# A change to a kernel

A Trainium2 kernel in raw Bass. Each change is traced through the code before it is run; then its result is given, and at the end why.

## The inputs

From the reference program:

~~~python
D_MODEL = 1024
BATCH = 1
SEQ = 2048
DEPTH = 1
POOL_WIDTH = 256
POOL_GROUPS = 4
POOL_WINDOWS = (2, 4, 8, 16)
POOL_GROUP_DIM = POOL_WIDTH // POOL_GROUPS
HGRN_HEADS = 4
HGRN_DK = 64
HGRN_DV = 64
HGRN_WIDTH = HGRN_HEADS * HGRN_DV
HGRN_CHUNK = 64
MIN_F = 1e-20
CONV_WIDTH = 256
CONV_K = 3
DIFF_HEADS = 4
DIFF_DH = 64
DIFF_WIDTH = DIFF_HEADS * 2 * DIFF_DH
Q_BLOCK = 128
N_BRANCH = 4
EPS = 1e-6
NEG = -1e30
IN_SPLITS = (
    POOL_WIDTH, POOL_WIDTH,
    HGRN_HEADS * HGRN_DK, HGRN_HEADS * HGRN_DK, HGRN_WIDTH, HGRN_WIDTH,
    CONV_WIDTH, CONV_WIDTH, CONV_WIDTH, CONV_WIDTH,
    DIFF_WIDTH, DIFF_WIDTH, DIFF_WIDTH, DIFF_WIDTH,
    N_BRANCH * D_MODEL,
)
D_IN = sum(IN_SPLITS)
IN_OFFSETS = tuple(int(v) for v in np.cumsum(IN_SPLITS)[:-1])
kernel_name = "hybrid_pool_hgrn2_conv_diffattn_block"
_drawn_inputs = setup_inputs
def setup_inputs(seed: int = 0) -> dict:
    key = jax.random.key(seed)
    ks = jax.random.split(key, 20)
    def nrm(k, shape, s):
        return jax.random.normal(k, shape, jnp.float32) * s
    D = D_MODEL
    return {
        "x": nrm(ks[0], (BATCH, SEQ, D), 1.0),
        "c": nrm(ks[1], (BATCH, D), 1.0),
        "w_ada": nrm(ks[2], (DEPTH, D, 3 * D), 0.5 * D ** -0.5),
        "b_ada": nrm(ks[3], (DEPTH, 3 * D), 0.02),
        "g_pre": 1.0 + nrm(ks[4], (DEPTH, D), 0.1),
        "g_post": 1.0 + nrm(ks[5], (DEPTH, D), 0.1),
        "w_in": nrm(ks[6], (DEPTH, D, D_IN), D ** -0.5),
        "pool_w": nrm(ks[7], (DEPTH, POOL_GROUPS, POOL_GROUP_DIM, POOL_GROUP_DIM), POOL_GROUP_DIM ** -0.5),
        "pool_scale": 1.0 + nrm(ks[8], (DEPTH, POOL_WIDTH), 0.1),
        "hgrn_lb": nrm(ks[9], (DEPTH, HGRN_HEADS * HGRN_DK), 1.0),
        "hgrn_norm": 1.0 + nrm(ks[10], (DEPTH, HGRN_DV), 0.1),
        "conv_w": nrm(ks[11], (DEPTH, CONV_K, CONV_WIDTH), CONV_K ** -0.5),
        "diff_lam": nrm(ks[12], (DEPTH, 4, DIFF_DH), 0.1),
        "diff_norm": 1.0 + nrm(ks[13], (DEPTH, 2 * DIFF_DH), 0.1),
        "w_merge_pool": nrm(ks[14], (DEPTH, POOL_WIDTH, D), POOL_WIDTH ** -0.5),
        "w_merge_hgrn": nrm(ks[15], (DEPTH, HGRN_WIDTH, D), HGRN_WIDTH ** -0.5),
        "w_merge_conv": nrm(ks[16], (DEPTH, CONV_WIDTH, D), CONV_WIDTH ** -0.5),
        "w_merge_diff": nrm(ks[17], (DEPTH, DIFF_WIDTH, D), DIFF_WIDTH ** -0.5),
        "w_out": nrm(ks[18], (DEPTH, D, D), D ** -0.5),
    }
def setup_inputs(seed=0):
    import zlib
    import numpy as np
    out = dict(_drawn_inputs(seed))
    spreads = {}
    factors = {'pool_scale': 4.326, 'hgrn_norm': 3.684, 'diff_lam': 8.0, 'diff_norm': 4.211}
    for name, (base, spread) in spreads.items():
        noise = np.random.default_rng([zlib.crc32(name.encode()), seed]).standard_normal(out[name].shape)
        drawn = base * np.exp(spread * noise) if base else spread * noise
        out[name] = __import__('jax').numpy.asarray(drawn.astype(out[name].dtype))
    for name, factor in factors.items():
        out[name] = (out[name] * factor).astype(out[name].dtype)
    return out
~~~

## The kernel

This version passes the check below. Parts that the changes do not touch are left out, as marked.

~~~python
import numpy as np
import concourse.bass as bass
from concourse import mybir
from contextlib import ExitStack
F32 = mybir.dt.float32
F32R = mybir.dt.float32r
U8 = mybir.dt.uint8
ACT = mybir.ActivationFunctionType
ALU = mybir.AluOpType
AX = mybir.AxisListType
P = 128
D = 1024
T = 2048
KD = D // P
KH = KD // 2
TG = 512
# ... lines 17 to 19 left out
MIX_TILES = 36
GATE_TILES = D_IN // P - MIX_TILES
LOCAL_TILES = 20
# ... lines 23 to 33 left out
HALVES = 2
TH = T // HALVES
PAIR_COLS = (24, 20, 28, 30, 32, 34, 26, 22) + (4, 6, 8, 0, 2, 10, 12, 14, 16, 18) + tuple(range(36, 68, 2))
NU = len(PAIR_COLS)
UNITS = HALVES * NU
PER = 7
PRODUCTS = PER * UNITS
REMADE = range(2, 6)
# ... lines 42 to 56 stand in the diff
def column(u):
    return PAIR_COLS[u % NU]
def made(n):
    return n < KEPT or n // PER - NU in REMADE
def stored(n):
    return n < KEPT and n // PER not in REMADE
# ... lines 63 to 67 left out
    return sum(stored(m) or not made(m) for m in range(n % RING, n, RING))
def kind(u):
    col = column(u)
    if col >= MIX_TILES or col < LOCAL_TILES:
        return "plain"
    return {20: "q", 24: "k", 28: "v", 32: "gate"}[col - col % 4]
def where(u, b):
    return column(u) + b // 2, TH * (u // NU) + TG * (b in (1, 2))
class Counts:
    def __init__(self):
        self.o_free, self.hb_free, self.index = {}, {}, {}
        self.low_index, self.turn_index = {}, {}
        o, hb, last = [0] * 4, [0] * 2, [None] * 4
# ... lines 81 to 87 stand in the diff
                    self.index[u, b] = p
                    self.hb_free[p] = hb[p % 2], low
                if what in ("plain", "gate", "k", "q"):
                    o[b] += 16
                    last[b] = ("stored", o[b])
# ... lines 93 to 110 left out
def trunk(nc, x, c, w_ada, b_ada, g_pre, g_post, w_in, consts, diff_lam, diff_norm, hgrn_lb, hgrn_norm, conv_w, pool_w, pool_scale,
          hT, wS, post_d, qB, kT, vT, gS, pT, gT, yT, w_merge, wmP):
    with ExitStack() as ctx:
        def sem(name):
            return ctx.enter_context(nc.semaphore(name))
        def tensors(stack, tag):
            return lambda name, shape, dt=F32: stack.enter_context(nc.sbuf_tensor(tag + name, shape, dt))
# ... lines 118 to 128 stand in the diff
        w_both = [sb(f"w_both{j}", [P, 2, KH, P], F32R) for j in range(RING)]
        w_hi, w_lo = [b[:, 0, :, :] for b in w_both], [b[:, 1, :, :] for b in w_both]
# ... lines 131 to 133 left out
        S = sb("S", [P, 2, P])
# ... lines 135 to 143 left out
        gb = [ctx.enter_context(nc.psum_tensor(f"gb{j}", [P, TG], F32)) for j in range(2)]
        with ExitStack() as first:
            sb, ps = tensors(first, "A_"), banks(first, "A_")
            x_all = sb("x_all", [P, 8, D])
            ada_acc = sb("ada_acc", [P, 2 * D])
            h11, h21 = sb("h11", [P, KH, TG]), sb("h21", [P, KH, TG])
            square = sb("square", [P, D])
            col_rows = sb("col_rows", [4 * KD, P])
            c_sig, c_act = sb("c_sig", [P, KD]), sb("c_act", [P, KD])
            g_col, b_col = sb("g_col", [P, KD]), sb("b_col", [P, 2 * KD])
            mod, sc1, gs = sb("mod", [P, 2 * KD]), sb("sc1", [P, KD]), sb("gs", [P, KD])
# ... lines 155 to 158 left out
            all_ones, ones = sb("all_ones", [P, P]), sb("ones", [P, 1])
            tp = [ps(f"tp{j}", [P, TG]) for j in range(5)]
            vb = ps("vb", [P, KH, P])
            tp.append(vb[:, :, :].rearrange("p k t -> p (k t)"))
            turned_cols = gb[1][:, COLS:COLS + 4 * KD]
# ... lines 164 to 171 stand in the diff
            sb, ps = tensors(second, "C_"), banks(second, "C_")
            PROBS = 6
            prob = [sb(f"prob{j}", [P, 2, TG]) for j in range(PROBS)]
            at = [sb(f"at{j}", [P, 4, P]) for j in range(2)]
            ks = sb("ks", [P, 2, T], F32R)
            v_tok = sb("v_tok", [P, NT, P])
            QT = 3
# ... lines 179 to 194 left out
        with ExitStack() as third:
# ... lines 196 to 206 left out
            X, QX = sb("X", [P, 2, NL, P]), sb("QX", [P, 2, NL, P])
# ... lines 208 to 226 left out
        s_made, whi, wlo = sem("s_made"), sem("w_hi_ready"), sem("w_lo_ready")
        w_kept = [sem(f"w_kept{j}") for j in range(RING)]
        product_done, copied, summed = sem("product_done"), sem("copied"), sem("summed")
        o_stored, hb_stored = [sem(f"o_stored{b}") for b in range(4)], [sem(f"hb_stored{j}") for j in range(2)]
        out_hi, out_lo, turned_v, copied_v = sem("out_hi"), sem("out_lo"), sem("turned_v"), sem("copied_v")
        h_hi_ready, h_lo_ready = sem("h_hi_ready"), sem("h_lo_ready")
        stage_loaded = [sem(f"stage_loaded{j}") for j in range(STAGES)]
        dchain, achain, pchain = sem("dchain"), sem("achain"), sem("pchain")
# ... lines 235 to 261 left out
        ada_in, ada_used, mod_summed = [sem_a(f"ada_in{j}") for j in range(KD)], sem_a("ada_used"), sem_a("mod_summed")
        mod_ready = sem_a("mod_ready")
        x_in = [sem_a(f"x_in{t}") for t in range(8)]
        squared, rooted, inverted, xn_ready = (sem_a(n) for n in ("squared", "rooted", "inverted", "xn_ready"))
        turned, h_by_v, h_by_a = sem_a("turned"), sem_a("h_by_vector"), sem_a("h_by_scalar")
        t1_made, t2_made, t3_made, t4_made = (sem_a(n) for n in ("t1_made", "t2_made", "t3_made", "t4_made"))
        h11_stored, h21_stored, h_stored = sem_a("h11_stored"), sem_a("h21_stored"), sem_a("h_stored")
# ... lines 269 to 271 left out
        def evicted(half, q):
# ... lines 273 to 286 stand in the diff
            return h_lo_ready, hi_count(half, j, kk)
# ... lines 288 to 290 left out
        ada_v = w_ada.rearrange("a (k p) n -> p (a k) n", p=P)
# ... lines 292 to 305 left out
        for half, (at0, span) in enumerate(ATTENTION):
# ... lines 307 to 312 left out
        def piece(half, s, lag=0):
# ... lines 314 to 342 left out
        def _(sp):
# ... lines 344 to 349 left out
            def load_w2(u):
                v = in_order(u)
                if v >= 2:
                    sp.wait_ge(wlo, PER * (v - 1))
                sp.dma_start(w2[v % 2][:, :, :], w_v[:, KH:KD, column(u) * P:(column(u) + 2) * P]).then_inc(w2_loaded[v % 2], 16)
            def output_made(u, b):
# ... lines 356 to 362 stand in the diff
                to = pT[col, :, t:t + TG] if col < LOCAL_TILES else gT[(col - MIX_TILES) % KD, t // TG, :, (col - MIX_TILES) // KD, :]
                sp.dma_start(to, o[b][:, :]).then_inc(o_stored[b], 16)
            def store_split(u, b):
                col, t = where(u, b)
                x = COUNTS.index[u, b] % 2
# ... lines 368 to 373 left out
                else:
                    to = qB[col - 20, t // P:t // P + 4].rearrange("b l m d t -> l (m d) b t")
# ... lines 376 to 389 left out
            def unit_of(half, col):
                return half * NU + PAIR_COLS.index(col - col % 2)
            def load_x(half, t):
# ... lines 393 to 399 stand in the diff
                else:
                    sp.wait_ge(mod_summed, 2)
                sp.dma_start(row_in, ada_v[:, k, 2 * D:3 * D]).then_inc(row_loaded, 16)
            def split_done(half, j, kk):
                sp.wait_ge(h_hi_ready, hi_count(half, j, kk))
                sp.wait_ge(*lo_count(half, j, kk))
# ... lines 406 to 538 left out
            sp.dma_start(col_rows[KD:3 * KD, :], b_ada[:, 0:2 * D].rearrange("a (k p) -> (a k) p", p=P)).then_inc(first_in, 16)
            sp.dma_start(col_rows[3 * KD:4 * KD, :], g_pre.rearrange("a (k p) -> (a k) p", p=P)).then_inc(first_in, 16)
# ... lines 541 to 559 stand in the diff
                         diff_lam.rearrange("a l d -> a (l d)").to_broadcast([P, 4 * DH])).then_inc(consts_in, 16)
# ... lines 561 to 567 left out
            sp.dma_start(pool_sc[:, :], pool_scale.rearrange("a (n p) -> p (a n)", p=P), allow_slow_non_contiguous=True).then_inc(consts_in, 16)
# ... lines 569 to 575 stand in the diff
                u, j = divmod(n, PER)
                if stored(n + LEAD - 1):
                    store_weights(n + LEAD - 1)
                if j == 1 and made(PER * (u + 1)):
# ... lines 580 to 589 stand in the diff
                        split_done(0, jj, 1)
                if PREP <= n < PREP + 8:
                    load_x(1, n - PREP)
                for kk in range(2):
                    if n == PREP + 14 + kk:
                        sp.wait_ge(*evicted(1, 2 * kk + 1))
# ... lines 596 to 672 left out
            sp.sem_clear(packed)
# ... lines 674 to 685 stand in the diff
        def _(pool):
            tt = nc.gpsimd.tensor_tensor
            chain = [0]
            def link(ins):
                chain[0] += 1
                ins.then_inc(pchain, 1)
# ... lines 692 to 698 stand in the diff
                pool.wait_ge(s_made, 4 * u + 1)
                tt(w1[:, :, P:2 * P], w1[:, :, P:2 * P], w2[u % 2][:, :, P:2 * P], ALU.add).then_inc(s_made, 1)
            def sum_s2(u):
                pool.wait_ge(s_made, 4 * u + 2)
# ... lines 703 to 710 stand in the diff
                    pool.wait_ge(cf_ready, i + 1)
# ... lines 712 to 792 left out
        def _(act):
            a = nc.scalar.activation
            chain = [0]
            def link(ins):
                chain[0] += 1
# ... lines 798 to 804 stand in the diff
                    if ring_uses(n):
                        act.wait_ge(w_kept[n % RING], 16 * ring_uses(n))
# ... lines 807 to 813 left out
            def load_weights(n):
                act.wait_ge(product_done, n - RING + 1)
                if stored(n - RING):
                    act.wait_ge(w_kept[n % RING], 16 * ring_uses(n))
                act.dma_start(w_both[n % RING][:, :, :, :].bitcast(F32).rearrange("p l k c -> p (l k c)"), wS[n - KEPT]).then_inc(w_kept[n % RING], 16)
            def output_free(u, b):
                if COUNTS.o_free[u, b] is not None:
# ... lines 821 to 839 stand in the diff
                    act.wait_ge(hb_stored[COUNTS.index[u, b] % 2], stored)
                if low:
                    act.wait_ge(out_lo, low)
            def out_high(u, b):
                x = COUNTS.index[u, b] % 2
# ... lines 845 to 851 left out
            def copy_v(u, b):
# ... lines 853 to 855 left out
                a(hb[x][:, :], vb[:, :, :].rearrange("p b e -> p (b e)"), ACT.Copy).then_inc(copied_v, 1)
            def root_x(half, t):
# ... lines 858 to 860 left out
                act.wait_ge(squared, y + 1)
# ... lines 862 to 875 stand in the diff
            def high_change(j, kk):
                if kk == 0:
                    act.wait_ge(product_done, PER * (NU - 1) + j + 1)
                act.wait_ge(stage_loaded[(2 * j + kk) % STAGES], 16 * ((2 * j + kk) // STAGES + 1))
                a(parts(h_hi[j], kk), stage[(2 * j + kk) % STAGES], ACT.Copy).then_inc(h_hi_ready, 1)
# ... lines 881 to 968 left out
            def tokens(i):
# ... lines 970 to 972 left out
                a(tok[:, :, :], b6[:, :, :], ACT.Copy).then_inc(tok_ready, 1)
            act.wait_ge(cols_turned, 1)
            a(c_sig[:, :], turned_cols[:, 0:KD], ACT.Sigmoid).then_inc(c_ready, 1)
# ... lines 976 to 1018 stand in the diff
                                copy_v(v, b)
# ... lines 1020 to 1088 left out
        def _(dve):
            tt, ts, stt = nc.vector.tensor_tensor, nc.vector.tensor_scalar, nc.vector.scalar_tensor_tensor
# ... lines 1091 to 1095 left out
            def low(n):
# ... lines 1097 to 1109 stand in the diff
                    dve.wait_ge(o_stored[b] if what == "stored" else turned_v, value)
            def out_low(u, b):
                x = COUNTS.index[u, b] % 2
                dve.wait_ge(out_hi, COUNTS.low_index[u, b] + 1)
                if kind(u) == "gate":
# ... lines 1115 to 1120 left out
            def norm_x(half, t):
                y = 8 * half + t
                dve.wait_ge(rooted, y + 1)
                nc.vector.reciprocal(rstd_x[:, y:y + 1], rt[:, y:y + 1]).then_inc(inverted, 1)
                dve.wait_ge(inverted, y + 1)
# ... lines 1126 to 1152 stand in the diff
                else:
                    dve.wait_ge(*lo_count(0, 1, 1))
                tt(parts(h21, kk), parts(h21, kk), parts(t2, kk), ALU.subtract).then_inc(t4_made, 1)
            def low_h(j, kk, half, src):
                dve.wait_ge(h_hi_ready, hi_count(half, j, kk))
                tt(parts(h_lo[j], kk), src, parts(h_hi[j], kk).bitcast(F32), ALU.subtract).then_inc(h_lo_ready, 1)
# ... lines 1159 to 1313 left out
            def finish(i):
# ... lines 1315 to 1320 left out
                stt(yh[:, :, :], rs[:, :, :], norm_h[:, :], sgate[i % 2][:, :, :], ALU.mult, ALU.mult).then_inc(fin_done, 1)
# ... lines 1322 to 1324 left out
            link(tt(c_act[:, :], turned_cols[:, 0:KD], c_sig[:, :], ALU.mult))
# ... lines 1326 to 1343 stand in the diff
                dve.wait_ge(mod_summed, m + 1)
# ... lines 1345 to 1396 stand in the diff
                    lv = lam_in[:, :, :].rearrange("p (a b) d -> p a b d", b=2)
                    link(tt(lam_p[:, :, :], lv[:, :, 0, :], lv[:, :, 1, :], ALU.mult))
                    nc.vector.tensor_reduce(lam_s[:, :], lam_p[:, :, :], AX.X, ALU.add).then_inc(lam_summed, 1)
                    tt(lb_x[:, :], lb_x[:, :], lb_x[:, :], ALU.subtract).then_inc(lb_sub, 1)
                    link(ts(norm_d[:, :], norm_d[:, :], 1.0 - LAM_INIT, None, ALU.mult))
# ... lines 1402 to 1496 left out
        def _(pe):
# ... lines 1498 to 1513 stand in the diff
                    else:
                        pe.wait_ge(w_kept[n % RING], 16 * (ring_uses(n) + 1))
# ... lines 1516 to 1522 stand in the diff
                    mm(to, hi[:, k, :], h_lo[j][:, k, :], start=False, stop=False, skip_group_check=True)
                    last = mm(to, lo[:, k, :], h_hi[j][:, k, :], start=False, stop=(k == KH - 1), skip_group_check=True)
                if part:
                    last.then_inc(product_done, 1)
            def turn_x(half, q):
                g, k = divmod(q, 8)
                pe.wait_ge(xn_ready, 8 * half + 4 * g + 4)
                if last_in_bank(half, q):
                    pe.wait_ge(*evicted(*last_in_bank(half, q)))
# ... lines 1532 to 1544 stand in the diff
                pe.wait_ge(row_used, KD)
                pe.wait_ge(*evicted(1, 15))
                pe.wait_ge(*evicted(1, 11))
                for half in range(2):
                    last = mm(tp[half][:, :], all_ones[:, :], row[:, half * TG:(half + 1) * TG], start=True, stop=True)
                last.then_inc(row_summed, 1)
            def output_made(u, b):
# ... lines 1552 to 1558 stand in the diff
                    pe.wait_ge(copied_v, v_turns[0])
# ... lines 1560 to 1563 left out
                for y in range(4):
                    last = nc.tensor.transpose(vb[:, y, :], o[b][:, y * P:(y + 1) * P], ident[:, :])
                last.then_inc(turned_v, 1)
                v_turns[0] += 1
            def scores(z):
# ... lines 1569 to 1576 left out
                for m in range(2):
# ... lines 1578 to 1580 left out
                    bank = sc[q % 3]
                    mm(bank[:, 0:w], qt[i % QT][:, 0, m, :], ks[:, m, p * TG:p * TG + w], start=True, stop=False)
                    last = mm(bank[:, 0:w], qt[i % QT][:, 1, m, :], ks[:, m, p * TG:p * TG + w], start=False, stop=True)
                    if z == begin[i]:
                        last = mm(bank[:, w - P:w], ident_r[:, :], causal_r[:, :], start=False, stop=True,
                                  skip_group_check=True)
# ... lines 1587 to 1628 left out
            def rounds(i, r):
# ... lines 1630 to 1639 left out
                for y in range(4):
                    level = 4 * (r % 2) + y
                    for h in range(2):
# ... lines 1643 to 1646 left out
                        else:
                            last = mm(score[r % 2][:, h, y, :], k_s[i % 2][rows_h, t, :], q_s[i % 2][rows_h, t, :], start=True, stop=True)
                last.then_inc(r_done, 1)
            def outputs(i):
# ... lines 1651 to 1659 left out
                for t in range(2):
                    mm(b6[:, t, :], S[:, t, :], qe[:, t, :], start=True, stop=False, skip_group_check=True)
                    for h in range(2):
                        mm(b6[64 * h:64 * h + 64, t, :], tok[:, t, 64 * h:64 * h + 64], AT[:, t, h, :], start=False, stop=True,
                           skip_group_check=True)
                for t in range(2):
                    mm(b6[:, 2 + t, :], pool_bd[:, t, :], win[:, t, :], start=True, stop=True, skip_group_check=True)
                for t in range(2):
                    last = mm(b7[:, t, :], tok[:, 2 + t, :], tok[:, t, :], start=True, stop=True)
# ... lines 1669 to 1673 left out
            def transposes(i):
# ... lines 1675 to 1678 left out
                for t in range(2):
                    nc.tensor.transpose(b6[:, t, :], in3[i % 2][:, 4 + t, :], ident[:, :])
                    last = nc.tensor.transpose(b6[:, 2 + t, :], kt[:, t, :], ident[:, :])
# ... lines 1682 to 1693 stand in the diff
                        product(n, part)
                    if (n, part) in att_at:
# ... lines 1696 to 1707 stand in the diff
                if n == PREP + 28:
# ... lines 1709 to 1722 left out
def merge_and_output(nc, x, wmP, w_out, gT, yT, post_d, out):
    with ExitStack() as ctx:
        def sb(name, shape, dt=F32):
            return ctx.enter_context(nc.sbuf_tensor("D_" + name, shape, dt))
        def sem(name):
            return ctx.enter_context(nc.semaphore("D_" + name))
        GB = 4
# ... lines 1730 to 1740 left out
        gate = [sb(f"gate{j}", [P, 4, TG]) for j in range(GB)]
# ... lines 1742 to 1870 left out
            def low(n, d):
                dve.wait_ge(m_hi_ready, n + 1)
                tt(m_lo[:, d, :], gate[d % GB][:, 0, :], m_hi[:, d, :].bitcast(F32), ALU.subtract).then_inc(m_lo_ready, 1)
# ... lines 1874 to 2048 left out
def hybrid_trunk(nc, A, consts, out):
    pT = nc.dram_tensor("pT_scratch", [LOCAL_TILES, P, T], F32).ap()
    gT = nc.dram_tensor("gT_scratch", [KD, NG, P, GATE_TILES // KD, TG], F32).ap()
    yT = nc.dram_tensor("yT_scratch", [NG, P, YC, TG], F32).ap()
    qB = nc.dram_tensor("qB_scratch", [HEADS, NT, 2, 2, DH, P], F32).ap()
# ... lines 2054 to 2056 left out
    wS = nc.dram_tensor("wS_scratch", [KEPT, P, 2 * KH * P], F32).ap()
# ... lines 2058 to 2081 left out
~~~

## The check

Each version is built for the chip and then run in the instruction-level simulator with its race detector on. The run must end, and the outputs must be finite and agree with the reference within bounds. A version can fail by a data race, a semaphore race, a deadlock, NaN or inf, wrong values, a read of memory that it has not written, or a refusal by the build. The simulator fills memory that was never written with NaN and refuses most reads of bytes that still belong to an earlier tile. The race detector takes semaphore waits and drains, with what follows from them, as order. Queue order serves between TensorE's matmuls and transposes, except in the row-tile case below; on another engine it does not order a compute instruction's write after an earlier compute instruction's read, whatever the distance. It also counts as data races, when nothing orders them, two engines on one PSUM bank and 32-partition quadrant, reads included; two matmuls from different row tiles of one tiling mode into one bank and quadrant; and two Pool instructions in which different Q7 cores both read or both write the same 16 partitions, the cores being counted from each operand's start partition. A wait on an engine's compute instruction covers its earlier compute instructions. Most reads of SBUF or PSUM bytes last written under another tensor's name are refused, padding included.

## Change 1, to the kernel above

~~~diff
--- before.py
+++ after.py
@@ -42,15 +42,39 @@
 KEPT = PER * NU
 SLOTS = PRODUCTS + 10
 LEAD, RING = 3, 4
-FIRST_ORDER = (0, 1, 2, 3, 5, 4, 6)
-TURN_BANK = ((0, 1, 2, 3, 4, 5, 0, 1, 2, 3, 2, 3, 4, 0, 1, 2), tuple(q % 5 for q in range(16)))
-WHOLE = 4
+FIRST_ORDER = (0, 3, 2, 5, 1, 4, 6)
+TURN_ORDER = ((0, 1, 2, 3, 8, 9, 10, 11, 4, 5, 6, 7, 12, 13, 14, 15), tuple(range(16)))
+TURN_BANK = ((0, 1, 2, 3, 2, 3, 4, 5, 4, 5, 0, 1, 0, 1, 0, 1), tuple(q % 5 for q in range(16)))
 COLS = 64
-ADA_GROUPS = (((4, 5), (6, 7)), ((4, 5, 6), (7,)))
-EVICT_V = ((4, 5), (0, 1, 2, 3, 8, 9, 10, 11))
-EVICT_A = ((0, 1, 2, 3, 8, 9, 10, 11, 6, 7, 12, 13, 14, 15), (4, 5, 6, 7, 12, 13, 14, 15))
+ADA_GROUPS = ((0, 1), (2, 3), (4, 5, 6), (7,))
+EVICT_V = ((1, 3, 9, 11, 13, 15), (0, 1, 2, 3, 8, 9, 10, 11))
+EVICT_A = ((0, 2, 8, 10, 12, 14, 4, 5, 6, 7), (4, 5, 6, 7, 12, 13, 14, 15))
 OUT_SLOT = {0: 3, 2: 6, 1: 7, 3: 8}
+FIRST_OUT = {0: 5, 1: 6, 2: 7, 3: 8}
 COPIED, SUMMED = (0, 2, 3, 6), (1, 4, 5)
+SUM_OF = {0: 1, 2: 4, 1: 5}
+def job(n):
+    u, j = divmod(n, PER)
+    return (u, FIRST_ORDER[j]) if u == 0 else (u, j)
+def place(u, j):
+    return FIRST_ORDER.index(j) if u == 0 else j
+def bank(n):
+    u, j = job(n)
+    return j % 2 if u == 0 else n % 2
+def bank_before(n):
+    same = [m for m in range(max(0, n - PER), n) if bank(m) == bank(n)]
+    return same[-1] if same else None
+def copied_at(u, j):
+    return 4 * u + 1 + sum(place(u, i) < place(u, j) for i in COPIED)
+def summed_at(u, j):
+    return 3 * u + 1 + sum(place(u, i) < place(u, j) for i in SUMMED)
+def out_slots(u):
+    return FIRST_OUT if u == 0 else OUT_SLOT
+def out_unit(n, b):
+    for u in (0, (n - OUT_SLOT[b]) // PER):
+        if 0 <= u < UNITS and PER * u + out_slots(u)[b] == n:
+            return u
+    return None
 ATTENTION = ((50, 60), (284, 71))
 BEGIN = (40, 270)
 MIX_BASE = [130 + 12 * i for i in range(8)] + [372 + 25 * i // 2 for i in range(8)]
@@ -81,7 +105,7 @@
         self.o_total, self.hb_total, self.low_total = {}, {}, {}
         p = low = turned = 0
         for u in range(UNITS):
-            for b in OUT_SLOT:
+            for b in out_slots(u):
                 self.o_free[u, b] = last[b]
                 what = kind(u)
                 if what != "plain":
@@ -118,11 +142,11 @@
         def banks(stack, tag):
             return lambda name, shape: stack.enter_context(nc.psum_tensor(tag + name, shape, F32))
         sb = tensors(ctx, "")
-        h_hi, h_lo = [sb("h_hi0", [P, KH, TG], F32R)], [sb("h_lo0", [P, KH, TG], F32R)]
+        h_hi, h_lo = ({j: sb(f"{name}{j}", [P, KH, TG], F32R) for j in FIRST_ORDER[0:2]} for name in ("h_hi", "h_lo"))
         with ExitStack() as zero:
             ada = [zero.enter_context(nc.sbuf_tensor(f"A_ada{k}", [P, 2 * D], F32)) for k in range(KD)]
-        h_hi += [sb(f"h_hi{j}", [P, KH, TG], F32R) for j in range(1, PER)]
-        h_lo += [sb(f"h_lo{j}", [P, KH, TG], F32R) for j in range(1, PER)]
+        for j in FIRST_ORDER[2:]:
+            h_hi[j], h_lo[j] = sb(f"h_hi{j}", [P, KH, TG], F32R), sb(f"h_lo{j}", [P, KH, TG], F32R)
         w1 = sb("w1", [P, KH, 2 * P])
         w2 = [sb(f"w2_{j}", [P, KH, 2 * P]) for j in range(2)]
         s2, s3 = sb("s2", [P, KH, P]), sb("s3", [P, KH, P])
@@ -164,8 +188,9 @@
             xt = [x_all[:, t, :] for t in range(8)]
             quarter = lambda ap: ap.rearrange("p (k t) -> p k t", t=TG)
             two = lambda a: quarter(x_all[:, a:a + 2, :].rearrange("p a n -> p (a n)"))
-            h12, h22, t2 = two(0), two(2), two(4)
-            operand = (h11, h21, t2, h11, h12, h22, h21)
+            h22, t2 = two(2), two(4)
+            quarters = ((h11, two(0), h21, h22), (h11, h21, two(0), h22))
+            operand = [(a, b, t2, a, c, d, b) for a, b, c, d in quarters]
             row_in, row = ada_acc[:, 0:D], ada_acc[:, D:2 * D]
             rows = [x_all[:, 6 + t, :] for t in range(2)]
         with ExitStack() as second:
@@ -273,14 +298,19 @@
             if q in EVICT_V[half]:
                 return h_by_v, half * len(EVICT_V[0]) + EVICT_V[half].index(q) + 1
             return h_by_a, half * len(EVICT_A[0]) + EVICT_A[half].index(q) + 1
-        def rows_of_h(q):
-            return (h11, h21, h12, h22)[q // 4][:, q % 4, :]
+        def rows_of_h(half, q):
+            return quarters[half][q // 4][:, q % 4, :]
+        def turned_at(half, q):
+            return 16 * half + TURN_ORDER[half].index(q) + 1
         def last_in_bank(half, q):
-            turns = [(m, r) for m in range(half + 1) for r in range(q if m == half else 16)]
+            turns = [(m, r) for m in range(half + 1) for r in TURN_ORDER[m]]
+            turns = turns[:turns.index((half, q))]
             same = [(m, r) for m, r in turns if TURN_BANK[m][r] == TURN_BANK[half][q]]
             return same[-1] if same else None
         def ada_half(ap, m):
             return ap.rearrange("p (s c) -> p s c", s=2)[:, :, m * TG:(m + 1) * TG]
+        def ada_group(k):
+            return [k in ks for ks in ADA_GROUPS].index(True)
         def hi_count(half, j, kk):
             return 2 * (PER * half + (j if half else FIRST_ORDER.index(j))) + kk + 1
         def lo_count(half, j, kk):
@@ -356,7 +386,7 @@
                 if b == 3:
                     sp.wait_ge(copied, 4 * u + 4)
                 else:
-                    sp.wait_ge(summed, 3 * u + {0: 1, 2: 2, 1: 3}[b])
+                    sp.wait_ge(summed, summed_at(u, SUM_OF[b]))
             def store_plain(u, b):
                 col, t = where(u, b)
                 output_made(u, b)
@@ -393,7 +423,7 @@
                 sp.dma_start(xt[t], x[0, half * TH + t * P:half * TH + (t + 1) * P, :]).then_inc(x_in[t], 16)
             def store_operand(j, kk):
                 sp.dma_start(hT[j, :, kk * 2 * TG:(kk + 1) * 2 * TG],
-                             operand[j][:, 2 * kk:2 * kk + 2, :].rearrange("p k t -> p (k t)")).then_inc({0: h11_stored, 1: h21_stored}.get(j, h_stored), 16)
+                             operand[1][j][:, 2 * kk:2 * kk + 2, :].rearrange("p k t -> p (k t)")).then_inc({0: h11_stored, 1: h21_stored}.get(j, h_stored), 16)
             def load_row(k):
                 if k:
                     sp.wait_ge(row_used, k)
@@ -541,19 +571,17 @@
             sp.dma_start(ident[:, :], consts["ident"]).then_inc(first_in, 16)
             for t in range(4):
                 load_x(0, t)
-            def load_ada(k):
-                sp.dma_start(ada[k][:, :], ada_v[:, k, 0:2 * D]).then_inc(ada_in[k], 16)
             def load_ada_half(m, k):
-                group = [k in ks for ks in ADA_GROUPS[m]].index(True)
-                sp.dma_start(ada_half(ada[k], m), ada_half(ada_v[:, k, 0:2 * D], m)).then_inc(ada_in[WHOLE + 2 * m + group], 16)
-            for k in range(WHOLE):
-                load_ada(k)
-                load_x(0, 4 + k)
-            for k in range(WHOLE, KD):
+                sp.dma_start(ada_half(ada[k], m), ada_half(ada_v[:, k, 0:2 * D], m)).then_inc(ada_in[4 * m + ada_group(k)], 16)
+            for k in range(KD):
                 load_ada_half(0, k)
+                if k in (1, 3, 4, 5):
+                    load_x(0, 4 + (1, 3, 4, 5).index(k))
             load_w1(0)
+            for k in range(2):
+                load_ada_half(1, k)
             load_w2(0)
-            for k in range(WHOLE, KD):
+            for k in range(2, KD):
                 load_ada_half(1, k)
             load_w2(1)
             sp.dma_start(lam_in[:, :, :].rearrange("p a d -> p (a d)"),
@@ -569,7 +597,7 @@
             sp.dma_start(inv_count[:, :], consts["inv_count"]).then_inc(consts_in, 16)
             def store_weights(n):
                 sp.wait_ge(wlo, made_before(n) + 1)
-                sp.dma_start(wS[n], w_both[n % RING][:, :, :, :].bitcast(F32).rearrange("p l k c -> p (l k c)")).then_inc(w_kept[n % RING], 16)
+                sp.dma_start(wS[PER * job(n)[0] + job(n)[1]], w_both[n % RING][:, :, :, :].bitcast(F32).rearrange("p l k c -> p (l k c)")).then_inc(w_kept[n % RING], 16)
             for n in range(LEAD - 1):
                 store_weights(n)
             for n in range(SLOTS):
@@ -580,10 +608,10 @@
                     load_w1(u + 1)
                 if j == 4 and made(PER * (u + 2)):
                     load_w2(u + 2)
-                for b, off in OUT_SLOT.items():
+                for b in OUT_SLOT:
                     for late in range(3):
-                        v, r = divmod(n - off - late, PER)
-                        if r == 0 and 0 <= v < UNITS and {"plain": 0, "v": 2}.get(kind(v), 1) == late:
+                        v = out_unit(n - late, b)
+                        if v is not None and {"plain": 0, "v": 2}.get(kind(v), 1) == late:
                             (store_plain if late == 0 else store_split if late == 1 else store_v)(v, b)
                 if n == PREP:
                     for jj in range(PER):
@@ -674,12 +702,12 @@
             for b in range(4):
                 sp.wait_ge(o_stored[b], COUNTS.o_total[UNITS - 1][b])
         def source(n):
-            u, j = divmod(n, PER)
+            u, j = job(n)
             u = in_order(u)
             return (w1[:, :, 0:P], w2[u % 2][:, :, 0:P], s2[:, :, :], w1[:, :, P:2 * P], s3[:, :, :],
-                    w2[u % 2][:, :, 0:P], w2[u % 2][:, :, P:2 * P])[j]
+                    w2[u % 2][:, :, 0:P] if u else s2[:, :, :], w2[u % 2][:, :, P:2 * P])[j]
         def operand_part(j, kk):
-            return operand[j][:, 2 * kk:2 * kk + 2, :]
+            return operand[0][j][:, 2 * kk:2 * kk + 2, :]
         def parts(to, kk):
             return to[:, 2 * kk:2 * kk + 2, :]
         @block.gpsimd
@@ -692,7 +720,7 @@
                 pool.wait_ge(pchain, chain[0])
             def sum_s3_s1(u):
                 if u:
-                    pool.wait_ge(wlo, PER * (u - 1) + 5)
+                    pool.wait_ge(wlo, PER * (u - 1) + 1 + place(u - 1, 4))
                 pool.wait_ge(w1_loaded, 16 * (u + 1))
                 tt(s3[:, :, :], w1[:, :, 0:P], w1[:, :, P:2 * P], ALU.subtract).then_inc(s_made, 1)
                 pool.wait_ge(w2_loaded[u % 2], 16 * (u // 2 + 1))
@@ -703,8 +731,9 @@
                 tt(s2[:, :, :], w1[:, :, P:2 * P], w1[:, :, 0:P], ALU.subtract).then_inc(s_made, 1)
             def sum_s4(u):
                 pool.wait_ge(s_made, 4 * u + 3)
-                pool.wait_ge(wlo, PER * u + 2)
-                tt(w2[u % 2][:, :, 0:P], w2[u % 2][:, :, 0:P], s2[:, :, :], ALU.subtract).then_inc(s_made, 1)
+                pool.wait_ge(wlo, PER * u + (2 if u else 1 + place(0, 2)))
+                to = w2[u % 2][:, :, 0:P] if u else s2[:, :, :]
+                tt(to, w2[u % 2][:, :, 0:P], s2[:, :, :], ALU.subtract).then_inc(s_made, 1)
             def scale_second(z):
                 i, p = pieces[z]
                 if z == begin[i]:
@@ -798,7 +827,7 @@
                 ins.then_inc(achain, 1)
                 act.wait_ge(achain, chain[0])
             def high(n):
-                u, j = divmod(n, PER)
+                u, j = job(n)
                 u = in_order(u)
                 if n >= RING:
                     act.wait_ge(product_done, n - RING + 1)
@@ -821,19 +850,19 @@
                     what, value = COUNTS.o_free[u, b]
                     act.wait_ge(o_stored[b] if what == "stored" else turned_v, value)
             def copy_out(n):
-                u, j = divmod(n, PER)
+                u, j = job(n)
                 act.wait_ge(product_done, n + 1)
                 b = {0: 0, 2: 1, 3: 3, 6: 3}[j]
                 if j == 6:
-                    act.wait_ge(summed, 3 * u + 2)
+                    act.wait_ge(summed, summed_at(u, 4))
                 else:
                     output_free(u, b)
-                a(o[b][:, :], gb[n % 2][:, :], ACT.Copy).then_inc(copied, 1)
+                a(o[b][:, :], gb[bank(n)][:, :], ACT.Copy).then_inc(copied, 1)
             def output_made(u, b):
                 if b == 3:
                     act.wait_ge(copied, 4 * u + 4)
                 else:
-                    act.wait_ge(summed, 3 * u + {0: 1, 2: 2, 1: 3}[b])
+                    act.wait_ge(summed, summed_at(u, SUM_OF[b]))
             def out_free(u, b):
                 stored, low = COUNTS.hb_free[COUNTS.index[u, b]]
                 if stored:
@@ -862,14 +891,15 @@
                 a(rt[:, y:y + 1], ss[:, y:y + 1], ACT.Sqrt, bias=epsb[:, :], scale=1.0 / D).then_inc(rooted, 1)
             def evict(half, q):
                 k = q % 8
-                act.wait_ge(turned, 16 * half + q + 1)
+                act.wait_ge(turned, turned_at(half, q))
                 if half and q < 8:
                     act.wait_ge(*lo_count(0, PER - 1, 1))
-                a(rows_of_h(q), tp[TURN_BANK[half][q]][:, :], ACT.Identity, scale=gs[:, k:k + 1],
+                a(rows_of_h(half, q), tp[TURN_BANK[half][q]][:, :], ACT.Identity, scale=gs[:, k:k + 1],
                   bias=mod[:, k:k + 1]).then_inc(h_by_a, 1)
             def high_h(j, kk):
                 if j in (0, 1, 5):
-                    act.wait_ge(*evicted(0, {0: (1, 3), 1: (5, 7), 5: (13, 15)}[j][kk]))
+                    for q in range(2):
+                        act.wait_ge(*evicted(0, {0: 0, 1: 4, 5: 12}[j] + 2 * kk + q))
                 else:
                     act.wait_ge({2: t2_made, 3: t1_made, 4: t3_made, 6: t4_made}[j], kk + 1)
                 a(parts(h_hi[j], kk), operand_part(j, kk), ACT.Copy).then_inc(h_hi_ready, 1)
@@ -976,43 +1006,39 @@
             act.wait_ge(ones_set, 3)
             for t in range(8):
                 root_x(0, t)
+            act.wait_ge(mod_ready, 1)
+            for q in (0, 2):
+                evict(0, q)
+            for kk in range(2):
+                high_h(0, kk)
+            for q in (8, 10):
+                evict(0, q)
             high(0)
-            act.wait_ge(mod_ready, 1)
             for kk in range(2):
-                for q in (2 * kk, 2 * kk + 1):
-                    evict(0, q)
-                high_h(0, kk)
-            for q in (8, 9):
-                evict(0, q)
+                high_h(3, kk)
             for n in range(1, LEAD):
                 high(n)
-            for q in (10, 11):
+            act.wait_ge(mod_ready, 2)
+            for q in (12, 14, 4, 5):
                 evict(0, q)
-            act.wait_ge(mod_ready, 2)
-            for q in (6, 7):
-                evict(0, q)
-            for kk in range(2):
-                high_h(1, kk)
-            for q in range(12, 16):
-                evict(0, q)
-            for kk in range(2):
-                high_h(2, kk)
             for n in range(SLOTS):
-                u, j = divmod(n, PER)
-                if n and n - 1 < PRODUCTS and (n - 1) % PER in COPIED:
+                if n and n - 1 < PRODUCTS and job(n - 1)[1] in COPIED:
                     copy_out(n - 1)
                 if n + LEAD < PRODUCTS:
                     if made(n + LEAD):
                         high(n + LEAD)
                     else:
                         load_weights(n + LEAD)
-                if n < 4:
+                if n == 2:
+                    for q in (6, 7):
+                        evict(0, q)
+                if n < PER - 2:
                     for kk in range(2):
-                        high_h(FIRST_ORDER[3 + n], kk)
-                for b, off in OUT_SLOT.items():
+                        high_h(FIRST_ORDER[2 + n], kk)
+                for b in OUT_SLOT:
                     for late in range(2):
-                        v, r = divmod(n - off - late, PER)
-                        if r == 0 and 0 <= v < UNITS:
+                        v = out_unit(n - late, b)
+                        if v is not None:
                             if late == 0 and kind(v) in ("q", "k", "gate"):
                                 out_high(v, b)
                             if late == 1 and kind(v) == "v":
@@ -1097,13 +1123,13 @@
                 dve.wait_ge(whi, made_before(n) + 1)
                 tt(w_lo[n % RING][:, :, :], source(n), w_hi[n % RING][:, :, :].bitcast(F32), ALU.subtract).then_inc(wlo, 1)
             def add_out(n):
-                u, j = divmod(n, PER)
+                u, j = job(n)
                 b, c = {1: (0, 0), 4: (2, 3), 5: (1, 1)}[j]
                 dve.wait_ge(product_done, n + 1)
-                dve.wait_ge(copied, 4 * u + {1: 1, 4: 3, 5: 2}[j])
+                dve.wait_ge(copied, copied_at(u, {1: 0, 4: 3, 5: 2}[j]))
                 if j == 4:
                     output_free(u, b)
-                tt(o[b][:, :], gb[n % 2][:, :], o[c][:, :], ALU.add).then_inc(summed, 1)
+                tt(o[b][:, :], gb[bank(n)][:, :], o[c][:, :], ALU.add).then_inc(summed, 1)
             def output_free(u, b):
                 if COUNTS.o_free[u, b] is not None:
                     what, value = COUNTS.o_free[u, b]
@@ -1126,27 +1152,35 @@
                 ts(xt[t], xt[t], rstd_x[:, y:y + 1], None, ALU.mult).then_inc(xn_ready, 1)
             def evict(half, q):
                 k = q % 8
-                dve.wait_ge(turned, 16 * half + q + 1)
+                dve.wait_ge(turned, turned_at(half, q))
                 if half and q < 8:
                     dve.wait_ge(h_hi_ready, 2 * PER)
-                ts(rows_of_h(q), tp[TURN_BANK[half][q]][:, :], gs[:, k:k + 1], mod[:, k:k + 1], ALU.mult, ALU.add).then_inc(h_by_v, 1)
+                ts(rows_of_h(half, q), tp[TURN_BANK[half][q]][:, :], gs[:, k:k + 1], mod[:, k:k + 1], ALU.mult, ALU.add).then_inc(h_by_v, 1)
+            def pair_evicted(half, q):
+                for r in (q, q + 1):
+                    dve.wait_ge(*evicted(half, r))
             def t1(half, kk):
-                dve.wait_ge(*evicted(half, 11))
+                h11, h21, h12, h22 = quarters[half]
+                pair_evicted(half, 8 + 2 * kk)
                 if half:
                     dve.wait_ge(h11_stored, 16 * 2)
                 else:
-                    dve.wait_ge(h_lo_ready, 2)
+                    dve.wait_ge(*lo_count(0, 0, 1))
                 tt(parts(h11, kk), parts(h12, kk), parts(h11, kk), ALU.subtract).then_inc(t1_made, 1)
             def t2_(half, kk):
-                dve.wait_ge(*evicted(half, 15))
+                h11, h21, h12, h22 = quarters[half]
+                pair_evicted(half, 12 + 2 * kk)
+                dve.wait_ge(turned, 16 * half + 16)
                 dve.wait_ge(t1_made, 2 * half + kk + 1)
                 tt(parts(t2, kk), parts(h22, kk), parts(h11, kk), ALU.subtract).then_inc(t2_made, 1)
             def t3(half, kk):
+                h11, h21, h12, h22 = quarters[half]
                 if half:
                     dve.wait_ge(*evicted(1, 15))
                 dve.wait_ge(t1_made, 2 * half + 2)
                 tt(parts(h12, kk), parts(h22, kk), parts(h12, kk), ALU.subtract).then_inc(t3_made, 1)
             def t4(half, kk):
+                h11, h21, h12, h22 = quarters[half]
                 dve.wait_ge(t2_made, 2 * half + kk + 1)
                 if half:
                     dve.wait_ge(h21_stored, 16 * 2)
@@ -1326,18 +1360,13 @@
             for t in range(4):
                 norm_x(0, t)
             def add_ada(k):
-                dve.wait_ge(ada_in[k], 16)
+                dve.wait_ge(ada_in[ada_group(k)], 16 * len(ADA_GROUPS[ada_group(k)]))
+                to, part = ada_half(ada_acc, 0), ada_half(ada[k], 0)
                 if k == 0:
-                    ts(ada_acc[:, :], ada[0][:, :], c_act[:, 0:1], None, ALU.mult).then_inc(ada_used, 1)
+                    ts(to, part, c_act[:, 0:1], None, ALU.mult).then_inc(ada_used, 1)
                 else:
                     dve.wait_ge(ada_used, k)
-                    stt(ada_acc[:, :], ada[k][:, :], c_act[:, k:k + 1], ada_acc[:, :], ALU.mult, ALU.add).then_inc(ada_used, 1)
-            def add_ada_half(m, k):
-                group = [k in ks for ks in ADA_GROUPS[m]].index(True)
-                if k == ADA_GROUPS[m][group][0]:
-                    dve.wait_ge(ada_in[WHOLE + 2 * m + group], 16 * len(ADA_GROUPS[m][group]))
-                dve.wait_ge(ada_used, k + m * (KD - WHOLE))
-                stt(ada_half(ada_acc, m), ada_half(ada[k], m), c_act[:, k:k + 1], ada_half(ada_acc, m), ALU.mult, ALU.add).then_inc(ada_used, 1)
+                    stt(to, part, c_act[:, k:k + 1], to, ALU.mult, ALU.add).then_inc(ada_used, 1)
             def finish_mod(m):
                 pair = lambda ap: ap.rearrange("p (s k) -> p s k", s=2)[:, :, KH * m:KH * m + KH]
                 rows_m = slice(KH * m, KH * m + KH)
@@ -1345,52 +1374,49 @@
                 link(tt(pair(mod[:, :]), pair(gb[m][:, 0:2 * KD]), pair(b_col[:, :]), ALU.add))
                 link(ts(sc1[:, rows_m], mod[:, KD + KH * m:KD + KH * m + KH], 1.0, None, ALU.add))
                 tt(gs[:, rows_m], sc1[:, rows_m], g_col[:, rows_m], ALU.mult).then_inc(mod_ready, 1)
-            for k in range(WHOLE):
+            for k in range(KD):
                 add_ada(k)
-                norm_x(0, 4 + k)
-            for k in range(WHOLE, KD):
-                add_ada_half(0, k)
+                if k in (1, 3, 5, 6):
+                    norm_x(0, 4 + (1, 3, 5, 6).index(k))
+            finish_mod(0)
+            for q in (1, 3, 9, 11):
+                evict(0, q)
             low(0)
-            finish_mod(0)
-            for k in range(WHOLE, KD):
-                add_ada_half(1, k)
             for kk in range(2):
                 low_h(0, kk, 0, operand_part(0, kk))
-            low(1)
+            for kk in range(2):
+                t1(0, kk)
+            for kk in range(2):
+                low_h(3, kk, 0, operand_part(3, kk))
+            for n in range(1, LEAD):
+                low(n)
             finish_mod(1)
             dve.wait_ge(mod_ready, 2)
-            for q in (4, 5):
+            for q in (13, 15):
                 evict(0, q)
-            low(2)
-            t1(0, 0)
-            for kk in range(2):
-                low_h(1, kk, 0, operand_part(1, kk))
-            t1(0, 1)
             for kk in range(2):
                 t2_(0, kk)
-            for kk in range(2):
-                low_h(2, kk, 0, operand_part(2, kk))
             for n in range(SLOTS):
-                if n and n - 1 < PRODUCTS and (n - 1) % PER in SUMMED:
+                if n and n - 1 < PRODUCTS and job(n - 1)[1] in SUMMED:
                     add_out(n - 1)
                 taken = [hs for hs in att_slot(n)[:1] if hs[0] == 0]
                 for half, s in taken:
                     end_units(half, s)
                 if n + LEAD < PRODUCTS and made(n + LEAD):
                     low(n + LEAD)
-                if n == 0:
+                if n == 2:
                     for kk in range(2):
                         t3(0, kk)
-                if n == 2:
+                if n in (0, 1, 2, 4, 5):
+                    j = FIRST_ORDER[2 + (0, 1, 2, 4, 5).index(n)]
+                    for kk in range(2):
+                        low_h(j, kk, 0, operand_part(j, kk))
+                if n == 4:
                     for kk in range(2):
                         t4(0, kk)
-                if n < 4:
-                    j = FIRST_ORDER[3 + n]
-                    for kk in range(2):
-                        low_h(j, kk, 0, operand_part(j, kk))
-                for b, off in OUT_SLOT.items():
-                    v, r = divmod(n - off, PER)
-                    if r == 0 and 0 <= v < UNITS and kind(v) in ("q", "k", "gate"):
+                for b in OUT_SLOT:
+                    v = out_unit(n, b)
+                    if v is not None and kind(v) in ("q", "k", "gate"):
                         out_low(v, b)
                 if n == 4:
                     dve.wait_ge(consts_in, 16 * 10)
@@ -1498,16 +1524,16 @@
             mm = nc.tensor.matmul
             v_turns, turns = [0], [0]
             def bank_free(n):
-                if n >= 2:
-                    u, j = divmod(n - 2, PER)
+                if bank_before(n) is not None:
+                    u, j = job(bank_before(n))
                     if j in SUMMED:
-                        pe.wait_ge(summed, 3 * u + SUMMED.index(j) + 1)
+                        pe.wait_ge(summed, summed_at(u, j))
                     else:
-                        pe.wait_ge(copied, 4 * u + COPIED.index(j) + 1)
+                        pe.wait_ge(copied, copied_at(u, j))
             def operand_ready(half, j):
                 pe.wait_ge(*lo_count(half, j, 1))
             def product(n, part):
-                u, j = divmod(n, PER)
+                u, j = job(n)
                 if part == 0:
                     if made(n):
                         pe.wait_ge(wlo, made_before(n) + 1)
@@ -1516,7 +1542,7 @@
                     if u % NU == 0:
                         operand_ready(u // NU, j)
                     bank_free(n)
-                to, fresh = gb[n % 2][:, :], j in (0, 1, 3)
+                to, fresh = gb[bank(n)][:, :], j in (0, 1, 3)
                 hi, lo = w_hi[n % RING], w_lo[n % RING]
                 for k in range(part * KH // 2, (part + 1) * KH // 2):
                     mm(to, hi[:, k, :], h_hi[j][:, k, :], start=(fresh and k == 0), stop=False, skip_group_check=True)
@@ -1532,13 +1558,21 @@
                 for y in range(4):
                     last = nc.tensor.transpose(tp[TURN_BANK[half][q]][:, y * P:(y + 1) * P], xt[4 * g + y][:, k * P:(k + 1) * P], ident[:, :])
                 last.then_inc(turned, 1)
-            def modulate(m):
-                pe.wait_ge(ada_used, KD + m * (KD - WHOLE))
+            def mod_columns(m):
+                return [KD * s + KH * m + y for s in range(2) for y in range(KH)]
+            def modulate_first():
+                pe.wait_ge(ada_used, KD)
                 pe.wait_ge(ones_set, 3)
-                for s in range(2):
-                    for y in range(KD * s + KH * m, KD * s + KH * m + KH):
-                        last = mm(gb[m][:, y:y + 1], ada_acc[:, y * P:(y + 1) * P], ones[:, :], start=True, stop=True)
+                for y in mod_columns(0):
+                    last = mm(gb[0][:, y:y + 1], ada_acc[:, y * P:(y + 1) * P], ones[:, :], start=True, stop=True)
                 last.then_inc(mod_summed, 1)
+            def modulate_second(k):
+                pe.wait_ge(ada_in[4 + ada_group(k)], 16 * len(ADA_GROUPS[ada_group(k)]))
+                for y in mod_columns(1):
+                    last = mm(gb[1][:, y:y + 1], ada[k][:, y * P:(y + 1) * P], c_act[:, k:k + 1],
+                              start=(k == 0 and y == KH), stop=(k == KD - 1), skip_group_check=True)
+                if k == KD - 1:
+                    last.then_inc(mod_summed, 1)
             def turn_columns():
                 nc.tensor.transpose(turned_cols, col_rows[:, :], ident[0:4 * KD, 0:4 * KD]).then_inc(cols_turned, 1)
             def sum_row():
@@ -1552,7 +1586,7 @@
                 if b == 3:
                     pe.wait_ge(copied, 4 * u + 4)
                 else:
-                    pe.wait_ge(summed, 3 * u + {0: 1, 2: 2, 1: 3}[b])
+                    pe.wait_ge(summed, summed_at(u, SUM_OF[b]))
             def turn_v(u, b):
                 output_made(u, b)
                 if v_turns[0]:
@@ -1682,12 +1716,16 @@
                 last.then_inc(t_done, 1)
             pe.wait_ge(first_in, 64)
             turn_columns()
-            for q in range(6):
+            for q in TURN_ORDER[0][0:6]:
                 turn_x(0, q)
-            modulate(0)
-            for q in range(6, 12):
+            modulate_first()
+            for k in range(KD):
+                modulate_second(k)
+                if k < 4:
+                    for q in TURN_ORDER[0][6 + 2 * k:8 + 2 * k]:
+                        turn_x(0, q)
+            for q in TURN_ORDER[0][14:16]:
                 turn_x(0, q)
-            modulate(1)
             for n in range(SLOTS):
                 for part in range(2):
                     if n < PRODUCTS:
@@ -1696,12 +1734,9 @@
                         attention_ahead(*att_at[n, part])
                     if (n, part) in att_behind:
                         attention_behind(*att_behind[n, part])
-                if n == 0:
-                    for q in range(12, 16):
-                        turn_x(0, q)
-                for b, off in OUT_SLOT.items():
-                    v, r = divmod(n - off, PER)
-                    if r == 0 and 0 <= v < UNITS and kind(v) == "v":
+                for b in OUT_SLOT:
+                    v = out_unit(n, b)
+                    if v is not None and kind(v) == "v":
                         turn_v(v, b)
                 if 0 <= n - PREP - 9 < 16:
                     turn_x(1, n - PREP - 9)
~~~

### Trace

1. Hunks in order.
- Constants: new `FIRST_ORDER`, `TURN_ORDER`, `TURN_BANK`, `ADA_GROUPS`, `EVICT_V/A`, `FIRST_OUT`; helpers `job`, `bank`, `copied_at`, `summed_at`, `out_unit`.
- `Counts` iterates `out_slots(u)`.
- `h_hi/h_lo` 0 and 3 are allocated before `ada`, the rest over it.
- `quarters`: half 0 is (h11, two(0), h21, h22).
- `turned_at`, `last_in_bank`, `ada_group`.
- SP: `summed_at`, `ada` loaded by halves on `ada_in[0..7]`, `wS` index through `job`.
- `source`, Pool `sum_s3_s1`, `sum_s4` (unit 0 writes `s2`).
- ACT and DVE: banks, eviction waits, new prologues.
- PE: `bank_free`, `modulate_first`, `modulate_second` (reads `ada`, `c_act`, writes `gb[1]`), all half-0 turns before product 0.

2. Half-0 turns. Order and `tp` bank: q0→0, 1→1, 2→2, 3→3, 8→4, 9→5, 10→0, 11→1, 4→2, 5→3, 6→4, 7→5, 12→0, 13→1, 14→0, 15→1. Each reuse waits on `evicted` of the previous holder: 10 on 0, 11 on 1, 4 on 2, 5 on 3, 6 on 8, 7 on 9, 12 on 10, 13 on 11, 14 on 12, 15 on 13. ACT evicts 0, 2, 8, 10, 12, 14, 4, 5, 6, 7 and DVE 1, 3, 9, 11, 13, 15, as the lists state. One engine reads each filling.

3. Does PE block itself? PE runs turns 10, 11 after `modulate_second(0)`, 4, 5 after k=1, 6, 7 after k=2, 12, 13 after k=3. Evictions 0 to 11 of those lists need only `mod_ready` 1. `mod_summed` reaches 2 at k=7, before turns 14 and 15. Turn 14 needs evict 12, behind `act.wait_ge(mod_ready, 2)`, given by `finish_mod(1)`. Before it DVE runs `low(0)`, `low_h(0)`, `t1`, `low_h(3)`, `low(1)`, `low(2)`, needing `high(0)`, `high_h(0)`, `high_h(3)`, `high(1)`, `high(2)`, all ahead of ACT's wait. `high_h(3)` needs `t1_made`, which DVE issues before `low_h(3)`. No cycle among these.

4. Weights for unit 0. n=0..6 maps to j=0, 3, 2, 5, 1, 4, 6. `high(1)` reads `w1[P:2P]` (s1 sum), `high(2)` reads `s2`, `high(3)` (j=5) reads `s2` after `sum_s4`. `sum_s4(0)` waits `wlo >= 1 + place(0,2) = 3`, which is `low(2)`, itself after `whi`; both readers of the old `s2` are done. `w2[0:P]` survives for j=1 at n=4. `sum_s3_s1(1)` waits `wlo >= 1+5 = 6`, covering the reads of `s3` (n=5), `w1` (n=0, 1) and `s2` (n=3). The `s_made` waits in `high` and the wait in `load_w1` are left out. `wS[7u+j]` matches `wS[n - KEPT]` in plain order.

5. PSUM for unit 0. Banks j%2: n0→0, n1→1, n2→0, n3→1, n4→1, n5→0, n6→0. Chains: bank 0 holds j0 fresh, j2, j4, j6; bank 1 holds j3 fresh, j5, then j1 fresh. In the old order bank 1 ran j1 fresh, j3 fresh, j5; the sums are the same. Copies run j0, j3, j2, j6 (counts 1, 2, 3, 4); sums j5, j1, j4 (1, 2, 3). `add_out` j5 waits `copied_at(0,2)=3`, j1 waits 1, j4 waits 2. `copy_out` j6 waits `summed_at(0,4)=3` before rewriting `o[3]`. n=7 uses bank 1 and waits on n=4 (summed 2); n=8 bank 0 waits on n=6 (copied 4). `FIRST_OUT` 5, 6, 7, 8 follows the sums at slots 5, 4, 6 and the copy at 7. `out_unit(3,0)` finds 0+5≠3 and returns None; `out_unit(10,0)` gives 1. Counts agree.

6. `modulate_second` accumulation. `mod_columns(1)` = 4..7, 12..15; only k=0, y=4 starts. The Trainium skill, PSUM — Partial Sum Buffer, states that the first flag clears the bits of the whole bank and later groups on disjoint columns overwrite, then add. The interleaved transposes go to `tp` banks. The result equals the sum over partitions of `ada·c_act`. `c_act` is ordered by `ada_used >= KD` in `modulate_first`. `ada_in[4+g]` totals are 32, 32, 48, 16 and are waited in full.

7. Does the new write to `gb[1]` meet readers of `turned_cols` (columns 64..95, same bank)? DVE's `c_act` line precedes `add_ada`, so `ada_used >= 8` covers it, and the ACT sigmoid feeds it through `c_ready`. The copies to `b_col` and `g_col` are left out (lines 1322 to 1324, before the `c_act` line in the DVE program). `finish_mod(0)` reads `gb[0]` only. Product 1 overwrites `gb[1]` after `wlo`/`lo_count` waits; is `finish_mod(1)`'s read of `gb[1]` covered?

8. Following that question. Product 1 (j=3, `gb[1]`, `start=True`) waits `wlo >= 2` (`low(1)`), `lo_count(0,3,1)` = 4 and `bank_before(1)` = None. Both DVE instructions come before `finish_mod(1)`. But PE ran turns 14 and 15 earlier: turn 15 waits on `evicted(0,13)`, issued by DVE after `finish_mod(1)` and `dve.wait_ge(mod_ready, 2)`. The read is covered. Product 0 on `gb[0]` follows `finish_mod(0)` the same way.

9. Aliasing of `ada` by `h_hi/h_lo` 2, 5, 1, 4, 6, `w1`, `w2`. Each `ada[k]` is 8 KiB per partition, 64 KiB in all; each `h` tensor is 8 KiB. `h_hi2, h_lo2, h_hi5, h_lo5, h_hi1, h_lo1, h_hi4, h_lo4` cover `ada0..7` exactly; `w1` lies beyond. First write is `high_h(2)` at slot 0, after `mod_ready` 2, which follows `mod_summed` 2, the last PE read of `ada`. DVE's reads ended at `ada_used` 8. Peak space is unchanged: 16 KiB before plus 64, below the 112 KiB of `h`. Half 1 of `ada_acc` is now unwritten in this phase, and nothing printed reads it: `modulate_first` reads column blocks 0..3 and 8..11.

10. `x_all` overlays in half 0. q8..11 now go to the separate `h21` tile, so no x rows are hit early. q12..15 write `two(2)` (rows 2, 3), read by turns 0..7 (g=0). `evict(0,12)` waits `turned_at` = 13, beyond positions 1..12 that include all of q0..7. q4..7 write `two(0)`: ACT evicts 4 and 5 after evict 14 waited on `turned` 15. `t2` is rows 4, 5, read by turns 8..15; `t2_` waits `turned >= 16`. Closed by those lines.

11. In-place updates. `t1` waits `lo_count(0,0,1)` and the evictions 8..11. `t3` at slot 2 overwrites `quarters[0][2]` after `t1_made` 2; the h22 evictions were awaited in `t2_`. `t4` at slot 4 rewrites `two(0)` and waits `lo_count(0,1,1)`; `low_h(1)` runs at slot 2 (index 2 gives `FIRST_ORDER[4]` = 1). The line of `t4` uses the local `h21`, correct.

12. Main loop cycles. ACT `high_h`: slot 0 j2, 1 j5, 2 j1 (after evicts 6, 7), 3 j4, 4 j6. DVE `low_h`: slots 0, 1, 2, 4, 5. ACT slot 4 waits `t4_made` from DVE slot 4, which needs `add_out(3)`, `low(7)` (ACT `high(7)` precedes `high_h(6)`), `low_h(4)`. Product 5 needs `low_h(4)` at slot 4, product 6 `low_h(6)` at slot 5; DVE slot 5 first needs product 4 only. `high(7)` needs `sum_s3_s1(1)` possibly, `wlo` 6 from DVE slot 2. At slot 4 ACT `high(7)` needs the new `w1`; its load guard is left out. `high_h(1)` waits on ACT's own evictions 4..7 by semaphore. `high_h(5)` waits on 12..15.

13. Half-1 evictions q<8 wait `lo_count(0,6,1)` = 14; `two(0)` in half 1 is written by q8..11, after those waits on DVE. Offsets in `evicted` use lengths 6 and 10. `sum_row` still names evictions 15 and 11 of half 1.

14. No printed line yields a fault. The riskiest new access is PE's accumulation into `gb[1]` with product 1 overwriting it, closed by `pe.wait_ge(*evicted(*last_in_bank(half, q)))` at turn 15. Residual doubt rests in the omitted `high`/`load_w1` waits; a data race would be the likeliest failure. The forecast is a pass.

Verdict before the run: it passes the check (chance of passing: 66 in 100).

### Result

The version failed with a data race.

~~~text
RaceCondition: Single-core race (core 0)
READ(A_gs) without proper synchronization with prior op WRITE(A_gs) which is DVE instruction #30, but this READ is only synchronized with DVE instructions through #29.
Prior Instruction I-10146 : DVE TensorTensor wait:S[dchain]>=4 out=[dt.float32@A_gs_set:[[8, 128], [1, 4]]] in=[dt.float32@A_sc1_set:[[8, 128], [1, 4]], dt.float32@A_g_col_set:[[8, 128], [1, 4]]] op=AluOpType.mult  update:S[A_mod_ready]++1
Current Instruction I-10148 : DVE TensorScalarPtr wait:S[A_turned]>=2 out=[dt.float32@A_h11_set+512:[[2048, 128], [1, 512]]] in=[dt.float32@A_tp1_set:[[512, 128], [1, 512]], dt.float32@A_gs_set+1:[[8, 128], [1, 1]], dt.float32@A_mod_set+1:[[16, 128], [1, 1]]] op0=AluOpType.mult reverse0=False op1=AluOpType.add reverse1=False apply_transpose=False is_tensor_scalar_addr=False is_scalar_tensor_tensor=False is_tensor_tensor_scan=False negate_second_output=False  update:S[A_h_by_vector]++1
~~~

## Trying a fix

The message sets DVE's write of `A_gs`, instruction #30, against a later DVE read of `A_gs` column 1, synchronized only through #29. The write is the last line of `finish_mod(0)`, which increments `mod_ready`. The read is `evict(0, 1)`: bank `tp1`, output at `h11` offset 512, and `turned` at least 2. That `turned` count follows the second transpose and not the `gs` write, and `dchain` 4 covers only the instructions before the write. The change set this off by placing `for q in (1, 3, 9, 11)` right behind `finish_mod(0)`; previously DVE evicted only after `mod_ready` 2. A repair can make DVE wait for `mod_ready` 1 between them. One wait before the loop covers all four evictions; ACT already has its own. The evictions of 13 and 15 already follow `mod_ready` 2.

~~~diff
--- before.py
+++ after.py
@@ -1380,4 +1380,5 @@
                     norm_x(0, 4 + (1, 3, 5, 6).index(k))
             finish_mod(0)
+            dve.wait_ge(mod_ready, 1)
             for q in (1, 3, 9, 11):
                 evict(0, q)
~~~

DVE's own increment of `mod_ready` satisfies the new wait, so it adds no cycle and changes no count or space. It orders `gs`, and with it the earlier `mod` and `sc1` writes, before all four reads. The later waits for the overlays, the banks and the in-place sums recount correctly. What remains is a second fault hidden behind this early one, most likely in the left-out waits of `high` or `load_w1`, which the new product order may not suit. Chance of passing: 77 in 100.

The patched version passed the check.

The run confirms that the wait before the four evictions removes the reported race and that the check finds nothing else; the patched version was not run on a chip. The patch cures the fault. It gives up only DVE's freedom to start `evict(0, 1)` before its own `gs` write has finished, and keeps the whole change. The second fault that the forecast feared in left-out waits did not show.

## Why change 1 failed

The rule that decides is the check's: queue order on DVE does not stand in for a wait between a write and a later read. In `finish_mod` the two `link` calls wait on `dchain`, which covers `mod` and `sc1`; the `gs` write carries only its `mod_ready` increment. Before the change `dve.wait_ge(mod_ready, 2)` stood before DVE's first evictions and covered both `gs` writes.

A chip is exposed too. The Trainium skill, VectorE: DVE Perf Modes, reports that with no semaphore between two consecutive DVE operations a freshly written per-partition scalar is read stale; it measured this with a `tensor_reduce` writer. Stale `gs` would likely scale that quarter row of `h11` wrongly (not run).

The trace in hindsight. Step 3 touched the place and passed over it: "Evictions 0 to 11 of those lists need only `mod_ready` 1." It took that need as met on both engines, because it asked only about deadlock. ACT has `act.wait_ge(mod_ready, 1)` before its evictions. The new DVE prologue prints `finish_mod(0)` followed directly by `for q in (1, 3, 9, 11):`, while the second half prints `finish_mod(1)`, then `dve.wait_ge(mod_ready, 2)`. Setting the two side by side, and listing the waits in DVE's `evict` (only `turned` for half 0), shows the unordered read. If "0 to 11" is read as eviction numbers, the sentence is also too wide: evictions 4..7 use k = 4..7 and need `mod_ready` 2, which ACT waits for.

Steps 2 and 10 checked the banks and destinations of the evictions, never their scalar operands. Step 9 gives "16 KiB before plus 64", but 16 KiB is the old figure: after the change four tensors, `h_hi` and `h_lo` 0 and 3, stand before `ada`, which is 32 KiB. Its conclusion holds, since 32 plus 64 is 96 KiB, below 112. Step 13 is also too wide, though it did not cause this fault: only ACT's half-1 evictions with q < 8 wait on `lo_count(0, PER - 1, 1)`; DVE's wait on `h_hi_ready` reaching `2 * PER` = 14. Step 14's "No printed line yields a fault" is false, and its doubt fell on the omitted waits of `high` and `load_w1`, which the patched version leaves as they were and passes with.

To carry over. When a reorder changes what stands between a DVE instruction and the earlier DVE instruction that writes one of its operands, pointer scalars included, check that a wait or a drain that covers the write is still between them, whatever the distance. The wait may be on the writer's own increment, on that of a later DVE compute instruction, or on another engine's increment that follows from the write.
